# A change to a kernel

A Trainium2 kernel in raw Bass. Each change is traced through the code before it is run; then its result is given, and at the end why.

## The inputs

From the reference program:

~~~python
D_MODEL = 1024
BATCH = 1
SEQ = 512
DEPTH = 2
N_EVEN = (DEPTH + 1) // 2
N_ODD = DEPTH // 2
NORM_EPS = 1e-6
SSD_HEAD_DIM = 64
SSD_HEADS = 16
SSD_GROUPS = 2
SSD_HEADS_PER_GROUP = SSD_HEADS // SSD_GROUPS
SSD_STATE = 128
SSD_CHUNK = 128
CONV_WIDTH = 4
D_SSM = SSD_HEADS * SSD_HEAD_DIM
CONV_DIM = D_SSM + 2 * SSD_GROUPS * SSD_STATE
GLA_HEADS = 4
GLA_KEY_DIM = D_MODEL // 2
GLA_VAL_DIM = D_MODEL
GLA_HEAD_K = GLA_KEY_DIM // GLA_HEADS
GLA_HEAD_V = GLA_VAL_DIM // GLA_HEADS
GLA_GATE_RANK = 16
GLA_GATE_NORM = 16.0
GLA_CHUNK = 64
IN_SIZES = (D_SSM, CONV_DIM, SSD_HEADS, GLA_KEY_DIM, GLA_KEY_DIM, GLA_VAL_DIM, GLA_VAL_DIM, GLA_GATE_RANK)
IN_COLS = sum(IN_SIZES)
MIX_WIDTH = D_SSM + GLA_VAL_DIM
MLA_HEADS = 16
MLA_NOPE = 64
MLA_ROPE = 32
MLA_V = 64
MLA_Q_RANK = 384
MLA_KV_RANK = 256
ROPE_THETA = 10000.0
ATTN_BLOCK = 128
FFN_HIDDEN = -(-(8 * D_MODEL) // (3 * 256)) * 256
DEPTH_2 = 1
HG_HEADS = 8
HG_DK = 128
HG_DV = 128
HG_CHUNK = 64
RET_HEADS = 4
def setup_inputs(seed=0):
    out = dict(first_inputs(seed))
    for name, value in second_inputs(seed + 1).items():
        if name != "x":
            out[name + "_2"] = value
    return out
def setup_inputs(seed=0):
    import zlib
    import numpy as np
    out = dict(_drawn_inputs(seed))
    spreads = {}
    factors = {'ssd_norm': 2.933,
     'gla_norm': 3.985,
     'mix_norm_odd': 5.926,
     'q_lora_norm': 8.0,
     'kv_lora_norm': 6.973,
     'q_nope_norm': 8.0,
     'q_rope_norm': 8.0,
     'k_nope_norm': 8.0,
     'k_rope_norm': 8.0,
     'norm_mix_w_2': 3.226,
     'hg_norm_w_2': 24.043,
     'norm_ffn_w_2': 27.424,
     'final_norm_w_2': 7.752}
    for name, (base, spread) in spreads.items():
        noise = np.random.default_rng([zlib.crc32(name.encode()), seed]).standard_normal(out[name].shape)
        drawn = base * np.exp(spread * noise) if base else spread * noise
        out[name] = jnp.asarray(drawn.astype(out[name].dtype))
    for name, factor in factors.items():
        out[name] = (out[name] * factor).astype(out[name].dtype)
    return out
~~~

## The kernel

This version passes the check below. Parts that the changes do not touch are left out, as marked.

~~~python
import math
from contextlib import ExitStack, nullcontext
import numpy as np
import concourse.bass as bass
from concourse import mybir
F32 = mybir.dt.float32
F32R = mybir.dt.float32r
I32 = mybir.dt.int32
U32 = mybir.dt.uint32
ALU = mybir.AluOpType
ACT = mybir.ActivationFunctionType
AX = mybir.AxisListType
# ... lines 13 to 16 left out
NCH = T // P
# ... lines 18 to 41 left out
def const_table():
# ... lines 43 to 54 left out
    for name, top, low in (("q_sum_even", 1.5, 3.0), ("q_sum_odd", 3.0, 1.5)):
        out[name] = np.where(s[None, :] < 64, top, low).astype(f) * out["ones64"]
# ... lines 57 to 89 left out
for _k, _v in const_table().items():
# ... lines 91 to 1059 left out
        S = c.sb(ctx, "state", [P, NG, CARRY, T])
# ... lines 1061 to 1268 left out
        S = c.sb(ctx, "S", [P, 2, CARRY, P])
# ... lines 1270 to 1639 left out
        S = c.sb(ctx, "S", [P, 2, 3, W])
# ... lines 1641 to 1998 left out
                    low(0, 2)
                    low(0, 3)
                    with pool.Fori(1, pairs) as p:
                        for m in range(4):
                            low(p, m)
                    pool.wait_ge(c.lo_done.sem, c.lo_done.at(2 + 2 * HT))
                    pool.sem_inc(c.lo_done.sem, 2)
                    pool.wait_ge(c.hi_done.sem, c.hi_done.at(2 * HT + 1))
                    pool.tensor_tensor(c.w_lo[:, 0:DW], c.ring[:, 0:DW], c.w_hi[:, 0:DW].bitcast(F32), ALU.subtract
                                       ).then_inc(c.lo_done.sem, 1)
                @block.tensor
                def _(pe):
                    def tile(m, k):
                        w0 = (2 * (m % 2) + m // 2) * D
                        at = slice(w0 + k * P, w0 + (k + 1) * P)
                        return passes(pe, c.ps[:, (m + 2) % 4, :], c.w_hi[:, at], c.w_lo[:, at], hh(k), hl(k), k == 0, k == DT - 1)
                    def piece(p, m):
                        w0 = slice((2 * (m % 2) + m // 2) * D, (2 * (m % 2) + m // 2 + 1) * D)
                        pe.wait_ge(c.hi_done.sem, c.hi_done.at(1 + m) + p * 4)
                        pe.wait_ge(c.bank_free.sem, c.bank_free.at(1 + m // 2) + p * 2)
                        mm = low_last(c, pe, c.ps[:, (m + 2) % 4, :], c.w_hi[:, w0], c.w_lo[:, w0], hh, hl, DT, True, True,
                                      c.lo_done.at(3 + m) + p * 4)
                        mm.then_inc(c.piece_free.sem, 1)
                    pe.wait_ge(c.lo_done.sem, c.lo_done.at(3))
                    for k in range(DT):
                        x_in.ready(pe, k)
                        mm = tile(0, k)
                    mm.then_inc(c.piece_free.sem, 1)
                    pe.wait_ge(c.lo_done.sem, c.lo_done.at(4))
                    for k in range(DT):
                        if k == DT // 2:
                            x_in.sum(pe)
                        mm = tile(1, k)
                    mm.then_inc(c.piece_free.sem, 1)
                    piece(0, 2)
                    piece(0, 3)
                    with pe.Fori(1, pairs) as p:
                        for m in range(4):
                            piece(p, m)
                @block.vector
                def _(dve):
                    dve.wait_ge(c.rstd_done.sem, c.rstd_done.at(1))
                    with dve.Fori(0, pairs) as p:
                        for r in range(2):
                            i = p * 2 + r
                            tile = lambda t: t[:, bass.ds(i, 1), :].rearrange("p a t -> p (a t)")
                            gate_bank, up_bank = (2 * r + 2) % 4, (2 * r + 3) % 4
                            dve.wait_ge(c.piece_free.sem, c.piece_free.at(5) + i * 2)
                            dve.tensor_tensor(gate[:, r, :], c.ps[:, gate_bank, :], c.r[:], ALU.mult).then_inc(c.c_ready.sem, 1)
                            dve.wait_ge(c.piece_free.sem, c.piece_free.at(6) + i * 2)
                            dve.tensor_tensor(up[:, r, :], c.ps[:, up_bank, :], c.r[:], ALU.mult).then_inc(c.d_ready.sem, 1)
                            dve.wait_ge(c.act_done.sem, c.act_done.at(1) + i)
                            dve.wait_ge(c.d_ready.sem, c.d_ready.at(1) + i)
                            dve.tensor_tensor(gate[:, r, :], gate[:, r, :], up[:, r, :], ALU.mult).then_inc(c.a_ready.sem, 1)
                            dve.wait_ge(c.a_ready.sem, c.a_ready.at(1) + i)
                            dve.tensor_copy(tile(hid_hi), gate[:, r, :]).then_inc(c.b_ready.sem, 1)
                            dve.wait_ge(c.b_ready.sem, c.b_ready.at(1) + i)
                            dve.tensor_tensor(tile(hid_lo), gate[:, r, :], tile(hid_hi).bitcast(F32), ALU.subtract
                                              ).then_inc(c.bank_free.sem, 1)
                    dve.wait_ge(c.bank_free.sem, c.bank_free.at(HT + 2))
        x_in.close(False)
        c.slot0_loaded.close(16 * HT)
        c.slot1_loaded.close(16 * HT)
        c.hi_done.close(2 * HT)
        c.lo_done.close(2 * HT + 2)
        c.piece_free.close(2 * HT + 2)
        c.act_done.close(HT)
        c.a_ready.close(HT)
        c.b_ready.close(HT)
        c.c_ready.close(HT)
        c.d_ready.close(HT)
        c.bank_free.close(HT)
        c.started = (2, 1)
        x_out = Input(c, ctx, weight)
        linear(c, d[f"w_down{layer}"], HT, DT, lambda k: hid_hi[:, k, :], lambda k: hid_lo[:, k, :], c.xT, add=True,
               makes=x_out, then=then, run=run, head=False, bank0=2, ahead=ahead)
    return x_out
HEADS = 16
MATS = ("ones64", "ones32", "swap", "future", "q_sum_even", "q_sum_odd")
TRIG = ("q_trig_even", "q_trig_odd")
def latent_attention(c, then, q, oq, x_in, run):
    nc, d = c.nc, c.dram
    hh, hl = (lambda k: c.h_hi[:, k, :]), (lambda k: c.h_lo[:, k, :])
    items = [(h, i) for h in range(HEADS) for i in range(NCH)]
    ni = len(items)
    pieces = [d["w_dqkv"][m] for m in range(3)] + [d["w_uk"]] + [d["w_uq"][m] for m in range(4)] + [d["w_uv"]]
    np_ = len(pieces)
    used = [2, 4, 6, 14, 18, 22, 26, 30, 38]
    loaded = (c.slot0_loaded, c.slot1_loaded)
    with ExitStack() as ctx:
        tally = c.tally
        mats_loaded, trig_loaded = tally("mats_loaded"), tally("trig_loaded")
        made, kept, tiles_read = tally("made"), tally("kept"), tally("tiles_read")
        lat_squared, lat_summed, lat_log, lat_rs = (
            tally("lat_squared"), tally("lat_summed"), tally("lat_log"), tally("lat_rs"))
        lat_normed, lat_high, lat_split = tally("lat_normed"), tally("lat_high"), tally("lat_split")
        rope_swapped, rope_turned, rope_made, rope_copied = (
            tally("rope_swapped"), tally("rope_turned"), tally("rope_made"), tally("rope_copied"))
        k_squared, k_summed, k_log, k_rs, k_normed = (
            tally("k_squared"), tally("k_summed"), tally("k_log"), tally("k_rs"), tally("k_normed"))
        q_squared, q_summed, q_log, q_rs, q_normed = (
            tally("q_squared"), tally("q_summed"), tally("q_log"), tally("q_rs"), tally("q_normed"))
        scored, masked, max_made, exp_done = tally("scored"), tally("masked"), tally("max_made"), tally("exp_done")
        turned, turn_kept, weighed = tally("turned"), tally("turn_kept"), tally("weighed")
        inverted, o_kept, o_turned, o_high, o_low = (
            tally("inverted"), tally("o_kept"), tally("o_turned"), tally("o_high"), tally("o_low"))
        key = c.sb(ctx, "k_heads", [P, HEADS, T])
        v = c.sb(ctx, "v", [P, NCH, D])
        trigs = c.sb(ctx, "q_trig", [P, 2, T])
        spare = c.sb(ctx, "spare", [P, T])
        mats = c.sb(ctx, "mats", [P, len(MATS), P])
        nm = c.sb(ctx, "neg_max", [P, 4])
        sm = c.sb(ctx, "row_sum", [P, 8])
        mat = {name: mats[:, m, :] for m, name in enumerate(MATS)}
        lat = v[:].rearrange("p j (a t) -> p (j a) t", t=T)
        kv_hi, kv_lo = c.h_hi[:, 3:5, :], c.h_lo[:, 3:5, :]
        cos, sin, rot = lat[:, 6, :], lat[:, 7, :], q[:, 7, :]
        tail = c.ring[:, PARTS - T:PARTS]
        q_sq = [lat[:, k, :] for k in (0, 1, 3, 4, 5, 7)] + [tail, spare[:]]
        probs = [c.ring[:, at:at + T] for at in (2 * T, 3 * T, SLOT + 2 * T)]
        turns = [tail, spare[:]]
        heads_out = [trigs[:, s, :].rearrange("p (i n) -> p i n", i=NCH) for s in range(2)]
        def kept_at(x):
            return kept.at(x + 1 if x < 6 else 2 * x - 4 if x < 14 else x + 9)
        def split_at(p):
            return c.lo_done.at(3 + p)
        with nullcontext(run) as block:
            @block.sync
            def _(sp):
                at = CONST_AT[MATS[0]][0]
                sp.wait_ge(c.bank_free.sem, c.bank_free.at(2))
                sp.wait_ge(c.squares_added.sem, c.squares_added.at(DT - 1))
                sp.dma_start(mats[:].rearrange("p m n -> p (m n)"), d["consts"][:, at:at + len(MATS) * P]
                             ).then_inc(mats_loaded.sem, 16)
                for p in range(2, np_):
                    if p == 4:
                        for dst, name in ((cos, "mla_cos"), (sin, "mla_sin"), (trigs[:, 0, :], TRIG[0]), (trigs[:, 1, :], TRIG[1])):
                            sp.dma_start(dst, c.const(name)).then_inc(trig_loaded.sem, 16)
                    s = p % 2
                    sp.wait_ge(c.lo_done.sem, split_at(p - 2))
                    sp.dma_start(c.ring[:, s * SLOT:s * SLOT + pieces[p].shape[1]], pieces[p]).then_inc(loaded[s].sem, 16)
                for s, piece in enumerate(then):
                    sp.wait_ge(c.lo_done.sem, split_at(np_ - 1))
                    sp.dma_start(c.ring[:, s * SLOT:s * SLOT + piece.shape[1]], piece).then_inc(loaded[s].sem, 16)
            @block.gpsimd
            def _(pool):
                def low(p):
                    at = slice(p % 2 * SLOT, p % 2 * SLOT + pieces[p].shape[1])
                    pool.wait_ge(c.hi_done.sem, c.hi_done.at(p + 1))
                    pool.tensor_tensor(c.w_lo[:, at], c.ring[:, at], c.w_hi[:, at].bitcast(F32), ALU.subtract
                                       ).then_inc(c.lo_done.sem, 1)
                x_in.last_added(pool)
                low_second(c, pool, 2 * D)
                for p in range(2, 6):
                    low(p)
                pool.wait_ge(rope_made.sem, rope_made.at(1))
                pool.wait_ge(c.lo_done.sem, split_at(5))
                for odd, rows in ((0, slice(64, P)), (1, slice(0, 64))):
                    pool.tensor_copy(key[:].rearrange("p (a b) t -> p a b t", b=2)[rows, :, odd, :],
                                     lat[rows, 2:3, :].broadcast_to([64, HEADS // 2, T])).then_inc(rope_copied.sem, 1)
                    pool.wait_ge(rope_copied.sem, rope_copied.at(odd + 1))
                for p in range(6, np_):
                    low(p)
                pool.wait_ge(c.lo_done.sem, split_at(np_ - 1))
                pool.sem_inc(c.lo_done.sem, 2)
                for s, piece in enumerate(then):
                    at = slice(s * SLOT, s * SLOT + piece.shape[1])
# ... lines 2166 to 2169 left out
            def _(pe):
# ... lines 2171 to 2220 left out
                def query_sum(h):
                    if h < 4:
                        pe.wait_ge(k_normed.sem, k_normed.at(2 * (h + 5)))
                    else:
                        pe.wait_ge(q_normed.sem, q_normed.at(h - 3))
                    pe.wait_ge(q_squared.sem, q_squared.at(h + 1))
                    pe.matmul(c.ps[:, 4 + h % 4, :], mat[("q_sum_even", "q_sum_odd")[h % 2]], q_sq[h % 8],
                              start=True, stop=True).then_inc(q_summed.sem, 1)
                def value(o):
                    if o == 0:
                        pe.wait_ge(c.lo_done.sem, split_at(8))
                    pe.wait_ge(kept.sem, kept_at(26 + o))
                    tt = slice(o % 4 * P, (o % 4 + 1) * P)
                    for k in range(2):
                        at = slice((o // 4 * 2 + k) * T, (o // 4 * 2 + k + 1) * T)
                        mm = passes(pe, c.ps[:, o % 4, :], kv_hi[:, k, tt], kv_lo[:, k, tt], c.w_hi[:, at], c.w_lo[:, at],
                                    k == 0, k == 1)
                    mm.then_inc(made.sem, 1)
                def score(n):
                    h, i = items[n]
                    if n < 3:
                        pe.wait_ge(kept.sem, kept_at(34 + n))
                    else:
                        pe.wait_ge(exp_done.sem, exp_done.at(n - 2))
                    if i == 0:
                        pe.wait_ge(q_normed.sem, q_normed.at(h + 1))
                    if n == 0:
                        pe.wait_ge(k_normed.sem, k_normed.at(HEADS))
                        pe.wait_ge(rope_copied.sem, rope_copied.at(2))
                    pe.matmul(c.ps[:, n % 3, 0:(i + 1) * P], q[:, h, i * P:(i + 1) * P], key[:, h, 0:(i + 1) * P],
                              start=True, stop=True).then_inc(scored.sem, 1)
                def turn(n):
                    i = items[n][1]
                    if n == 0:
                        pe.wait_ge(kept.sem, kept_at(37))
                    if n == 1:
                        pe.wait_ge(q_normed.sem, q_normed.at(HEADS))
                    pe.wait_ge(exp_done.sem, exp_done.at(n + 1))
                    if n >= 2:
                        pe.wait_ge(turn_kept.sem, turn_kept.at(n - 1))
                    for j in range(i + 1):
                        mm = pe.transpose(c.ps[:, 3 + n % 2, j * P:(j + 1) * P], probs[n % 3][:, j * P:(j + 1) * P], c.ident)
                    mm.then_inc(turned.sem, 1)
                def weigh(n):
                    h, i = items[n]
                    pe.wait_ge(turn_kept.sem, turn_kept.at(n + 1))
                    if n >= 2:
                        pe.wait_ge(o_kept.sem, o_kept.at(n - 1))
                    for j in range(i + 1):
                        mm = pe.matmul(c.ps[:, 5 + n % 2, 0:64], turns[n % 2][:, j * P:(j + 1) * P],
                                       v[:, j, 64 * h:64 * h + 64], start=j == 0, stop=j == i)
                    mm.then_inc(weighed.sem, 1)
                def turn_out(k):
                    pe.wait_ge(o_kept.sem, o_kept.at(8 * (k + 1)))
                    if k:
                        pe.wait_ge(o_low.sem, o_low.at(k))
                    for i in range(NCH):
                        mm = pe.transpose(c.ps[:, 7, i * P:(i + 1) * P], heads_out[k % 2][:, i, :], c.ident)
                    mm.then_inc(o_turned.sem, 1)
                def first_latents():
                    pe.wait_ge(c.lo_done.sem, split_at(0))
                    for x in range(2):
                        for k in range(DT):
                            if x == 0:
                                x_in.ready(pe, k)
                            elif k == DT // 2:
                                x_in.sum(pe)
                            at = slice(x * D + k * P, x * D + (k + 1) * P)
                            mm = passes(pe, c.ps[:, x, :], c.w_hi[:, at], c.w_lo[:, at], hh(k), hl(k), k == 0, k == DT - 1)
                        mm.then_inc(made.sem, 1)
                first_latents()
                pe.wait_ge(mats_loaded.sem, mats_loaded.at(16))
                for x in range(2, 6):
                    latent(x)
                    if x == 2:
                        latent_sum(4, c.ones, (0, 1))
                    if x == 3:
                        latent_sum(5, mat["ones32"], (2,))
                for i in range(8):
                    keys(i)
                    if i == 1:
                        latent_sum(6, c.ones, (3, 4, 5))
                    if i == 3:
                        pe.wait_ge(lat_normed.sem, lat_normed.at(3))
                        pe.matmul(c.ps[:, 7, :], mat["swap"], lat[:, 2, :], start=True, stop=True).then_inc(rope_swapped.sem, 1)
                for g in range(4):
                    for r in range(4):
                        if g < 2:
                            key_sum(4 * g + r)
                        else:
                            query_sum(4 * (g - 2) + r)
                    for r in range(4):
                        query(4 * g + r)
                for r in range(4):
                    query_sum(8 + r)
                for o in range(6):
                    value(o)
                for r in range(4):
                    query_sum(12 + r)
                value(6)
                value(7)
                score(0)
                score(1)
                for n in range(ni):
                    if n + 2 < ni:
                        score(n + 2)
                    turn(n)
                    if n:
                        weigh(n - 1)
                    if n % 8 == 3 and n > 8:
                        turn_out(n // 8 - 1)
                weigh(ni - 1)
                turn_out(7)
            @block.scalar
            def _(act):
                def high(p, s, width):
                    at = slice(s * SLOT, s * SLOT + width)
                    act.copy(c.w_hi[:, at], c.ring[:, at]).then_inc(c.hi_done.sem, 1)
                def high_piece(p):
                    s = p % 2
                    act.wait_ge(loaded[s].sem, loaded[s].at(16 * (p // 2 + 1)))
                    act.wait_ge(made.sem, made.at(used[p - 2]))
                    high(p, s, pieces[p].shape[1])
                def latent_square(k):
                    act.wait_ge(kept.sem, kept_at(k))
                    act.activation(q[:, k, :], lat[:, k, :], ACT.Square).then_inc(lat_squared.sem, 1)
                def latent_log(g):
                    act.wait_ge(lat_summed.sem, lat_summed.at(g + 1))
                    act.activation(c.ps[:, 4 + g, :], c.ps[:, 4 + g, :], ACT.Ln, bias=c.eps[:],
                                   scale=1.0 / (256, 32, 384)[g]).then_inc(lat_log.sem, 1)
                def latent_exp(g):
                    act.wait_ge(lat_log.sem, lat_log.at(g + 1))
                    act.activation(c.ps[:, 4 + g, :], c.ps[:, 4 + g, :], ACT.Exp, scale=-0.5).then_inc(lat_rs.sem, 1)
                def latent_high(dst, k, n):
                    act.wait_ge(lat_normed.sem, lat_normed.at(k + 1))
                    act.copy(dst, lat[:, k, :]).then_inc(lat_high.sem, 1)
                def key_square(i):
                    act.wait_ge(made.sem, made.at(7 + i))
                    act.activation(q[:, 8 + i, :], c.ps[:, i % 4, :], ACT.Square).then_inc(k_squared.sem, 1)
                def key_rs(tiles):
                    for i in tiles:
                        act.wait_ge(k_summed.sem, k_summed.at(i + 1))
                        act.activation(c.ps[:, 4 + i % 4, :], c.ps[:, 4 + i % 4, :], ACT.Ln, bias=c.eps[:],
                                       scale=1.0 / 64).then_inc(k_log.sem, 1)
                    for i in tiles:
                        act.wait_ge(k_log.sem, k_log.at(i + 1))
                        act.activation(c.ps[:, 4 + i % 4, :], c.ps[:, 4 + i % 4, :], ACT.Exp, scale=-0.5
                                       ).then_inc(k_rs.sem, 1)
                def query_square(h):
                    act.wait_ge(kept.sem, kept_at(14 + h))
                    if h >= 8:
                        act.wait_ge(q_summed.sem, q_summed.at(h - 7))
                    act.activation(q_sq[h % 8], q[:, h, :], ACT.Square).then_inc(q_squared.sem, 1)
                def query_rs(tiles):
                    for h in tiles:
                        act.wait_ge(q_summed.sem, q_summed.at(h + 1))
                        act.activation(c.ps[:, 4 + h % 4, :], c.ps[:, 4 + h % 4, :], ACT.Ln, bias=c.eps[:]
                                       ).then_inc(q_log.sem, 1)
                    for h in tiles:
                        act.wait_ge(q_log.sem, q_log.at(h + 1))
                        act.activation(c.ps[:, 4 + h % 4, :], c.ps[:, 4 + h % 4, :], ACT.Exp, scale=-0.5
                                       ).then_inc(q_rs.sem, 1)
                def exp(n):
                    i = items[n][1]
                    act.wait_ge(max_made.sem, max_made.at(n + 1))
                    if n >= 3:
                        act.wait_ge(turned.sem, turned.at(n - 2))
                    act.activation(probs[n % 3][:, 0:(i + 1) * P], c.ps[:, n % 3, 0:(i + 1) * P], ACT.Exp,
                                   bias=nm[:, n % 4:n % 4 + 1], accum_out=sm[:, n % 8:n % 8 + 1]).then_inc(exp_done.sem, 1)
                def keep_turn(n):
                    i = items[n][1]
                    act.wait_ge(turned.sem, turned.at(n + 1))
                    if n >= 2:
                        act.wait_ge(weighed.sem, weighed.at(n - 1))
                    act.copy(turns[n % 2][:, 0:(i + 1) * P], c.ps[:, 3 + n % 2, 0:(i + 1) * P]).then_inc(turn_kept.sem, 1)
                def out_high(k):
                    act.wait_ge(o_turned.sem, o_turned.at(k + 1))
                    act.copy(oq[:, 2 * k, :], c.ps[:, 7, :]).then_inc(o_high.sem, 1)
                act.preload_act_table_set(LOG_AND_EXP)
                x_in.last_squares(act)
                split_second(c, act, 2 * D, 0)
                x_in.root(act)
                latent_square(0)
                latent_square(1)
                high_piece(2)
                latent_square(2)
                latent_log(0)
                high_piece(3)
                latent_square(3)
                latent_log(1)
                latent_exp(0)
                latent_exp(1)
                latent_square(4)
                act.wait_ge(tiles_read.sem, tiles_read.at(1))
                for k in range(2):
                    latent_high(kv_hi[:, k, :], k, k)
                latent_square(5)
                high_piece(4)
                for i in range(4):
                    key_square(i)
                latent_log(2)
                latent_exp(2)
                key_square(4)
                key_square(5)
                for k in range(3):
                    latent_high(hh(k), 3 + k, 2 + k)
                key_square(6)
                key_square(7)
                for g in range(4):
                    high_piece(5 + g)
                    if g < 2:
                        key_rs(range(4 * g, 4 * g + 4))
                    else:
                        query_rs(range(4 * (g - 2), 4 * (g - 2) + 4))
                    for r in range(4):
                        query_square(4 * g + r)
                query_rs(range(8, 12))
                query_rs(range(12, 16))
                exp(0)
                exp(1)
                for n in range(ni):
                    keep_turn(n)
                    if n + 2 < ni:
                        exp(n + 2)
                    if n in (4, 6):
                        s = n // 2 - 2
                        act.wait_ge(loaded[s].sem, loaded[s].at(16 * ((np_ + 1 - s) // 2 + 1)))
                        act.wait_ge(made.sem, made.at(38))
                        high(np_ + s, s, then[s].shape[1])
                    if n % 8 == 4 and n > 8:
                        out_high(n // 8 - 1)
                out_high(7)
            @block.vector
            def _(dve):
                ch = Chain(c.dve_chain, dve)
                def keep(x, dst, bank):
                    dve.wait_ge(made.sem, made.at(x + 1))
                    dve.tensor_copy(dst, c.ps[:, bank, :]).then_inc(kept.sem, 1)
                def keep_latent(x):
                    dve.wait_ge(made.sem, made.at(x + 1))
                    dve.tensor_tensor(lat[:, x, :], c.ps[:, x % 2, :], c.r[:], ALU.mult).then_inc(kept.sem, 1)
                def latent_norm(k):
                    name, col, g = (("kv_lora_norm", 0, 0), ("kv_lora_norm", 1, 0), ("k_rope_norm", 0, 1),
                                    ("q_lora_norm", 0, 2), ("q_lora_norm", 1, 2), ("q_lora_norm", 2, 2))[k]
                    dve.wait_ge(kept.sem, kept_at(k))
                    dve.wait_ge(lat_rs.sem, lat_rs.at(g + 1))
                    dve.scalar_tensor_tensor(lat[:, k, :], lat[:, k, :], c.col(name, col), c.ps[:, 4 + g, :],
                                             ALU.mult, ALU.mult).then_inc(lat_normed.sem, 1)
                def latent_low(dst, hi, k, n):
                    dve.wait_ge(lat_high.sem, lat_high.at(n + 1))
                    dve.tensor_tensor(dst, lat[:, k, :], hi.bitcast(F32), ALU.subtract).then_inc(lat_split.sem, 1)
                def keep_keys(i):
                    dve.wait_ge(k_squared.sem, k_squared.at(i + 1))
                    dve.tensor_copy(key[0:64, 2 * i, :], c.ps[0:64, i % 4, :]).then_inc(kept.sem, 1)
                    dve.tensor_copy(key[64:P, 2 * i + 1, :], c.ps[64:P, i % 4, :]).then_inc(kept.sem, 1)
                def norm_keys(i):
                    dve.wait_ge(kept.sem, kept_at(6 + i))
                    dve.wait_ge(k_rs.sem, k_rs.at(i + 1))
                    for odd, rows in ((0, slice(0, 64)), (1, slice(64, P))):
                        t = key[rows, 2 * i + odd, :]
                        at = COL_AT["k_nope_norm"][0]
                        dve.scalar_tensor_tensor(t, t, c.cols[rows, at:at + 1], c.ps[rows, 4 + i % 4, :],
                                                 ALU.mult, ALU.mult).then_inc(k_normed.sem, 1)
                def keep_query(h):
                    dve.wait_ge(made.sem, made.at(15 + h))
                    dve.tensor_tensor(q[:, h, :], c.ps[:, h % 4, :], trigs[:, h % 2, :], ALU.mult
                                      ).then_inc(kept.sem, 1)
                def norm_query(h):
                    dve.wait_ge(kept.sem, kept_at(14 + h))
                    dve.wait_ge(q_rs.sem, q_rs.at(h + 1))
                    dve.scalar_tensor_tensor(q[:, h, :], q[:, h, :], c.col(("q_norm_even", "q_norm_odd")[h % 2]),
                                             c.ps[:, 4 + h % 4, :], ALU.mult, ALU.mult).then_inc(q_normed.sem, 1)
                def keep_value(o):
                    keep(30 + o, v[:, o % 4, o // 4 * T:(o // 4 + 1) * T], o % 4)
                def top(n, beside=None):
                    i = items[n][1]
                    dve.wait_ge(scored.sem, scored.at(n + 1))
                    block_ = c.ps[:, n % 3, i * P:(i + 1) * P]
                    dve.tensor_tensor(block_, block_, mat["future"], ALU.add).then_inc(masked.sem, 1)
                    if beside is not None:
                        invert(beside)
                    dve.wait_ge(masked.sem, masked.at(n + 1))
                    dve.reduce_max(nm[:, n % 4:n % 4 + 1], c.ps[:, n % 3, 0:(i + 1) * P], AX.X, negate=True
                                   ).then_inc(max_made.sem, 1)
                def invert(n):
                    s = sm[:, n % 8:n % 8 + 1]
                    dve.wait_ge(exp_done.sem, exp_done.at(n + 1))
                    dve.reciprocal(s, s).then_inc(inverted.sem, 1)
                def keep_out(n):
                    h, i = items[n]
                    dve.wait_ge(inverted.sem, inverted.at(n + 1))
                    dve.wait_ge(weighed.sem, weighed.at(n + 1))
                    k = h // 2
                    if n % 8 == 0 and k >= 2:
                        dve.wait_ge(o_turned.sem, o_turned.at(k - 1))
                    dve.tensor_scalar(heads_out[k % 2][:, i, h % 2 * 64:h % 2 * 64 + 64], c.ps[:, 5 + n % 2, 0:64],
                                      sm[:, n % 8:n % 8 + 1], None, ALU.mult).then_inc(o_kept.sem, 1)
                def out_low(k):
                    dve.wait_ge(o_high.sem, o_high.at(k + 1))
                    dve.tensor_tensor(oq[:, 2 * k + 1, :], c.ps[:, 7, :], oq[:, 2 * k, :].bitcast(F32), ALU.subtract
                                      ).then_inc(o_low.sem, 1)
                dve.wait_ge(c.rstd_done.sem, c.rstd_done.at(1))
                for x in range(4):
                    keep_latent(x)
                for k in range(3):
                    latent_norm(k)
                keep_latent(4)
                for k in range(2):
                    latent_low(kv_lo[:, k, :], kv_hi[:, k, :], k, k)
                keep_latent(5)
                for i in range(4):
                    keep_keys(i)
                for k in range(3):
                    latent_norm(3 + k)
                keep_keys(4)
                keep_keys(5)
                for k in range(3):
                    latent_low(hl(k), hh(k), 3 + k, 2 + k)
                keep_keys(6)
                keep_keys(7)
                dve.wait_ge(trig_loaded.sem, trig_loaded.at(64))
                dve.wait_ge(rope_swapped.sem, rope_swapped.at(1))
                dve.tensor_tensor(rot, c.ps[:, 7, :], sin, ALU.mult).then_inc(rope_turned.sem, 1)
                ch.link(dve.tensor_tensor(lat[:, 2, :], lat[:, 2, :], cos, ALU.mult))
                dve.wait_ge(rope_turned.sem, rope_turned.at(1))
                dve.tensor_tensor(lat[:, 2, :], lat[:, 2, :], rot, ALU.add).then_inc(rope_made.sem, 1)
                for h in range(4):
                    keep_query(h)
                for i in range(4):
                    norm_keys(i)
                for g in range(1, 4):
                    for r in (0, 2):
                        keep_query(4 * g + r)
                        keep_query(4 * g + r + 1)
                        if g == 1:
                            norm_keys(4 + r)
                            norm_keys(5 + r)
                        else:
                            norm_query(4 * (g - 2) + r)
                            norm_query(4 * (g - 2) + r + 1)
                for r in (0, 2):
                    keep_value(r)
                    keep_value(r + 1)
                    norm_query(8 + r)
                    norm_query(9 + r)
                for o in range(4, 8):
                    keep_value(o)
                for h in range(12, 16):
                    norm_query(h)
                top(0)
                top(1)
                for n in range(ni):
                    if n + 2 < ni:
                        top(n + 2, n - 2 if n >= 2 else None)
                    elif n >= 2:
                        invert(n - 2)
                    if n >= 2:
                        keep_out(n - 2)
                    if n % 8 == 5 and n > 8:
                        out_low(n // 8 - 1)
                for n in (ni - 2, ni - 1):
                    invert(n)
                    keep_out(n)
                out_low(7)
                dve.wait_ge(o_low.sem, o_low.at(8))
                ch.close()
    c.hi_done.close(np_)
    c.lo_done.close(np_ + 2)
    c.slot0_loaded.close(16 * ((np_ + 1) // 2))
    c.slot1_loaded.close(16 * (np_ // 2))
    x_in.close(False)
    c.bank_free.close(2)
    c.started = (2, 2)
def mla(c, x_in, run, joint):
    d = c.dram
    with ExitStack() as ctx:
        q = c.sb(ctx, "q_heads", [P, HEADS, T])
        oq = c.over(q, "o_heads", [P, HEADS, T], F32R)
        latent_attention(c, first_pieces(d["w_o"]), q, oq, x_in, run)
        run = joint.pop_all()
        run.close()
        x_out = Input(c, ctx, lambda k: c.col("ffn_norm1", k))
        block = joint.enter_context(c.nc.Block())
        linear(c, d["w_o"], DT, DT, lambda k: oq[:, 2 * k, :], lambda k: oq[:, 2 * k + 1, :], c.xT, add=True,
               makes=x_out, then=first_gate_up(d, 1), run=block, ahead=4)
    return x_out, block
def forget_gates(c, f, F, lower):
    def bounds(act):
        act.wait_ge(c.a_ready.sem, c.a_ready.at(2))
        act.activation(lower[:, 0:16], lower[:, 0:16], ACT.Exp).then_inc(c.b_ready.sem, 1)
    def sigmoid(k):
        return lambda act: act.activation(f[:, k, :], f[:, k, :], ACT.Sigmoid).then_inc(c.act_done.sem, 1)
    def vector(dve):
        ch = Chain(c.dve_chain, dve)
        a0, a1 = COL_AT["lb0"][0], COL_AT["lb1"][0]
        lb0, lb1 = c.cols[:, a0:a0 + 8], c.cols[:, a1:a1 + 8]
        ch.link(dve.tensor_tensor(lower[:, 16:24], lb0, lb1, ALU.max))
        dve.tensor_tensor(lower[:, 0:8], lb0, lower[:, 16:24], ALU.subtract).then_inc(c.a_ready.sem, 1)
        dve.tensor_tensor(lower[:, 8:16], lb1, lower[:, 16:24], ALU.subtract).then_inc(c.a_ready.sem, 1)
        dve.wait_ge(c.b_ready.sem, c.b_ready.at(1))
        ch.link(dve.tensor_tensor(lower[:, 8:16], lower[:, 0:8], lower[:, 8:16], ALU.add))
        ch.link(dve.reciprocal(lower[:, 8:16], lower[:, 8:16]))
        ch.link(dve.tensor_tensor(lower[:, 0:8], lower[:, 0:8], lower[:, 8:16], ALU.mult))
        ch.link(dve.tensor_scalar(lower[:, 8:16], lower[:, 0:8], -1.0, 1.0, ALU.mult, ALU.add))
        for k in range(8):
            dve.wait_ge(c.act_done.sem, c.act_done.at(k + 1))
            dve.tensor_scalar(F[:, k, :], f[:, k, :], lower[:, 8 + k:9 + k], lower[:, k:k + 1],
                              ALU.mult, ALU.add).then_inc(c.dve_done.sem, 1)
        for k in range(8):
            dve.wait_ge(c.dve_done.sem, c.dve_done.at(k + 1))
            dve.tensor_scalar(f[:, k, :], F[:, k, :], -1.0, 1.0, ALU.mult, ALU.add).then_inc(c.d_ready.sem, 1)
        dve.wait_ge(c.d_ready.sem, c.d_ready.at(8))
        ch.close()
    return vector, [bounds] + [sigmoid(k) for k in range(8)]
class Rotary:
    def __init__(self, c, ctx, qk):
        self.c, self.qk = c, qk
        self.cos = c.sb(ctx, "cos", [P, T])
        self.sin = c.sb(ctx, "sin", [P, T])
        self.decay = c.sb(ctx, "gammas", [P, 4, T])
        self.tmp = c.sb(ctx, "rotary", [P, 2, T])
        self.trig_loaded, self.decay_loaded = c.tally("trig_loaded"), c.tally("gammas_loaded")
        self.by_sin, self.by_cos, self.turned = c.tally("by_sin"), c.tally("by_cos"), c.tally("turned")
        self.loads = ([(self.cos[:], c.const("ret_cos"), self.trig_loaded), (self.sin[:], c.const("ret_sin"), self.trig_loaded)]
                      + [(self.decay[:, h, :], c.const(f"ret_decay{h}"), self.decay_loaded) for h in range(4)])
    def vector(self, dve):
        dve.wait_ge(self.trig_loaded.sem, self.trig_loaded.at(32))
        self.turn(dve, range(4))
    def rest(self, dve):
        self.turn(dve, range(4, 8))
        dve.wait_ge(self.turned.sem, self.turned.at(16))
    def turn(self, dve, pairs):
        tmp = self.tmp
        for n in pairs:
# ... lines 2655 to 2969 left out
def peer_stream(c, hh, hl, out):
    nc, d = c.nc, c.dram
    w = d["w_peer_q"]
    with ExitStack() as ctx:
# ... lines 2974 to 3007 left out
        top = c.sb(ctx, "largest", [P, 32])
# ... lines 3009 to 3051 left out
        with nc.Block() as block:
# ... lines 3053 to 3428 left out
            def _(dve):
# ... lines 3430 to 3487 left out
                ch.link(dve.tensor_copy(top[:], heads[:, :, 0]))
                dve.tensor_tensor(heads, heads, top[:].unsqueeze(2).broadcast_to([P, 32, K16]), ALU.subtract
# ... lines 3490 to 3609 left out
def layout(i):
# ... lines 3611 to 3679 left out
    return {k: np.ascontiguousarray(v) for k, v in out.items()}
def kernel(**inputs):
# ... lines 3682 to 3684 left out
    arrays = {f"in_{k}": v for k, v in layout({k: np.asarray(v) for k, v in inputs.items()}).items()}
    dram = {k[3:]: nc.dram_tensor(k, v.shape, mybir.dt.from_np(v.dtype), kind="ExternalInput").ap()
            for k, v in arrays.items()}
# ... lines 3688 to 3696 left out
~~~

## The check

Each version is built for the chip and then run in the instruction-level simulator with its race detector on. The run must end, and the outputs must be finite and agree with the reference within bounds. A version can fail by a data race, a semaphore race, a deadlock, NaN or inf, wrong values, a read of memory that it has not written, or a refusal by the build. The simulator fills memory that was never written with NaN and refuses most reads of bytes that still belong to an earlier tile. The race detector takes semaphore waits and drains, with what follows from them, as order. Queue order serves between TensorE's matmuls and transposes, except in the row-tile case below; on another engine it does not order a compute instruction's write after an earlier compute instruction's read, whatever the distance. It also counts as data races, when nothing orders them, two engines on one PSUM bank and 32-partition quadrant, reads included; two matmuls from different row tiles of one tiling mode into one bank and quadrant; and two Pool instructions in which different Q7 cores both read or both write the same 16 partitions, the cores being counted from each operand's start partition. A wait on an engine's compute instruction covers its earlier compute instructions. Most reads of SBUF or PSUM bytes last written under another tensor's name are refused, padding included.

## Change 1, to the kernel above

~~~diff
--- before.py
+++ after.py
@@ -2311,16 +2311,19 @@
                             query_sum(4 * (g - 2) + r)
                     for r in range(4):
                         query(4 * g + r)
+                value(0)
+                value(1)
                 for r in range(4):
                     query_sum(8 + r)
-                for o in range(6):
+                for o in range(2, 7):
                     value(o)
-                for r in range(4):
-                    query_sum(12 + r)
-                value(6)
+                score(0)
+                query_sum(12)
+                query_sum(13)
+                score(1)
+                query_sum(14)
+                query_sum(15)
                 value(7)
-                score(0)
-                score(1)
                 for n in range(ni):
                     if n + 2 < ni:
                         score(n + 2)
@@ -2435,8 +2438,9 @@
                     for r in range(4):
                         query_square(4 * g + r)
                 query_rs(range(8, 12))
-                query_rs(range(12, 16))
                 exp(0)
+                query_rs(range(12, 14))
+                query_rs(range(14, 16))
                 exp(1)
                 for n in range(ni):
                     keep_turn(n)
@@ -2563,12 +2567,14 @@
                     keep_value(r + 1)
                     norm_query(8 + r)
                     norm_query(9 + r)
-                for o in range(4, 8):
-                    keep_value(o)
+                keep_value(4)
+                keep_value(5)
+                top(0)
+                keep_value(6)
+                top(1)
+                keep_value(7)
                 for h in range(12, 16):
                     norm_query(h)
-                top(0)
-                top(1)
                 for n in range(ni):
                     if n + 2 < ni:
                         top(n + 2, n - 2 if n >= 2 else None)
~~~

### Trace

1. Hunks, in order.
   - PE: `value(0)` and `value(1)` (banks 0, 1) move before `query_sum(8..11)` (banks 4-7). `value(2..6)` follow, then `score(0)`, `query_sum(12)`, `query_sum(13)`, `score(1)`, `query_sum(14)`, `query_sum(15)`, `value(7)`. Semaphores: `made`, `q_summed`, `scored`.
   - ACT: `exp(0)` moves before the square-root work of heads 12-15, which is split into `query_rs(range(12, 14))` and `query_rs(range(14, 16))`. It touches banks 4-7, `probs[0]`, `q_log`, `q_rs`, `exp_done`.
   - DVE: `top(0)` goes between `keep_value(5)` and `keep_value(6)`, and `top(1)` between `keep_value(6)` and `keep_value(7)`; `norm_query(12..15)` then come last. It touches `v`, `nm`, `kept`, `scored`, `max_made`, `q_normed`.

2. Do the counts still name the same events? The increments of `made` come in the order 6 latents, 8 keys, 16 queries, 8 values, so `keep_value(o)` waits `made.at(31 + o)`, and the values still issue 0 to 7. `kept_at(30 + o)` is 39+o and DVE still keeps values in order. `q_summed` still rises by head 0 to 15, and so do `q_log`, `q_rs` and `q_normed`. `scored` and `max_made` go by n. The totals are unchanged.

3. Deadlock? PE `value(0)` waits `split_at(8)`, which needs Pool `low(8)` and so ACT `high_piece(8)`. That one waits `made.at(used[6])` = 26, the queries up to head 11, and PE has issued through `query(15)` by then. `score(0)` waits `kept_at(34)` = 43, value 4, which DVE keeps before `top(0)`. `top(0)` waits `scored` 1, and `score(0)` is behind `value(6)`, which waits `kept_at(32)`, value 2. `query_sum(12)` waits `q_normed.at(9)`, from `norm_query(8)`, already passed on DVE, and `q_squared.at(13)`, from group 3 on ACT. `score(1)` waits value 5. ACT's `exp(0)` waits `max_made` 1, which needs nothing from ACT after `query_rs(8..11)`. `query_sum(15)` waits `q_normed.at(12)`, from `norm_query(11)`. `value(7)` waits `kept_at(33)`, value 3. No cycle appears.

4. PSUM banks: does an early score or value meet a reader? `value(0)` in bank 0 waits `kept_at(26)`, query 12's evacuation; `value(1)` waits query 13's. `score(0)` reuses bank 0 after value 4 is kept, `score(1)` bank 1 after value 5. While `top(0)` works in bank 0, PE uses bank 4, 5, 1, 6, 7 or 3. `query_sum(12)` into bank 4 follows `norm_query(8)`'s read. `turn(0)` in bank 3 waits `kept_at(37)`, value 7; `turn(1)` in bank 4 waits `q_normed.at(HEADS)`. The banks are guarded.

5. SBUF under `v`: which bytes do the kept values take? `lat = v[:].rearrange("p j (a t) -> p (j a) t", t=T)` with D = 2T, so lat index is 2j + a. `keep_value(o)` writes `v[:, o % 4, o // 4 * T:...]`, lat index 2(o%4) + o//4:
   - o = 0 → lat 0, 1 → lat 2, 2 → lat 4, 3 → lat 6,
   - o = 4 → lat 1, 5 → lat 3, 6 → lat 5, 7 → lat 7.

   `q_sq = [lat[:, k, :] for k in (0, 1, 3, 4, 5, 7)] + [tail, spare[:]]` shares this storage. The squares of heads 8-13 lie in lat 0, 1, 3, 4, 5, 7; heads 14 and 15 use tail and spare. So each keep must come after the `query_sum` that reads its slice.

6. `keep_value(0)` against `query_sum(8)`, both on lat 0. Is the write ordered after the read? The write is `dve.tensor_copy(dst, c.ps[:, bank, :])` behind `made.at(31)`, which `value(0)`'s last matmul raises. Before the change PE issued `query_sum(8..11)` ahead of `value(0)`, so that wait covered the reads. Now `query_sum(8)` is issued after `value(1)`. A wait covers only earlier PE instructions, so `made` 31 says nothing of it.

7. Could another DVE wait supply the order? Just before `keep_value(0)` DVE runs `keep_query(14)`, `keep_query(15)`, `norm_query(6)`, `norm_query(7)`. The last waits `q_rs.at(8)`, which covers sums up to head 7. The first DVE wait that implies `q_summed` 9 is in `norm_query(8)`, `q_rs.at(9)`, after `keep_value(0)` and `keep_value(1)`. In the other direction, `query_sum(8)` waits only `q_normed.at(5)` and `q_squared.at(9)`, both of which precede the keep. Neither access is ordered with the other: PE reads lat 0 while DVE may write it. The Trainium skill's big-picture page says the engines run in parallel and unsynced access to the same memory is a hazard. This is a data race on every schedule as far as ordering goes.

8. The remaining keeps. `keep_value(1)` writes lat 2, which no square uses; Pool's rope copies of it precede `low(8)` through the `rope_copied` waits and so precede `value(0)`. `keep_value(2)` on lat 4 follows `query_sum(11)` by PE order through `made` 33; values 4 and 5, on lat 1 and lat 3, follow `query_sum(9)` and `query_sum(10)` likewise.

9. `keep_value(6)` on lat 5, which head 12's squares occupy: its wait is `made.at(37)`, from `value(6)`. The DVE wait before it, `scored` 1 in `top(0)`, comes from `score(0)`. Both are issued before `query_sum(12)`, the reader of lat 5. Before the change, `query_sum(12..15)` preceded `value(6)`. A second unordered pair of the same kind. `keep_value(7)` on lat 7 is different: `query_sum(13)` is ahead of `value(7)`, and `made` 38 covers it.

10. `exp(0)` into `probs[0]`, ring columns 2T to 3T: could it hit the unsplit w_uv piece in slot 0? `low(8)` finished before `value(0)`, through `split_at(8)`, and `max_made` 1 follows from `score(0)` behind it. That closes for the piece. `keep_turn(0)` overwrites tail after `turned` 1, and `turn(0)` is behind `query_sum(14)` on PE; spare follows in the same way. No operand is new in kind, so legality and space are as they were.

11. Weighing: semaphore counts, banks and liveness hold. Two write-after-read pairs lost their order, met in this sequence: `keep_value(0)` against `query_sum(8)` on lat 0, then `keep_value(6)` against `query_sum(12)` on lat 5. Wrong values would need the copy actually to win; the missing order needs no such timing. The forecast is a data race, first on the `v` slice shared with `q_sq[0]`.

Verdict before the run: it fails with a data race (chance of passing: 3 in 100).

### Result

The version failed with a data race.

~~~text
RaceCondition: Single-core race (core 0)
WRITE(v_61) without proper synchronization with prior op READ(v_61) which is PE instruction #3736, but this WRITE is only synchronized with PE instructions through #3729.
Prior Instruction I-5464 :  PE Matmult wait:S[acum_stored_2]>=25 out=[dt.float32@ps_set+2048:[[4096, 128], [1, 512]]] in=[dt.float32@v_61_set:[[4096, 128], [1, 512]], dt.float32@mats_64_set+512:[[768, 128], [1, 128]]] start_tensor_calc=True stop_tensor_calc=True tile_size=(128, 128) tile_position=(0, 0)  update:S[keep_loaded_1]++1
Current Instruction I-7081 : DVE TensorCopy wait:S[decay_loaded0_3]>=55 out=[dt.float32@v_61_set:[[4096, 128], [1, 512]]] in=[dt.float32@ps_set:[[4096, 128], [1, 512]]]  update:S[carried_loaded_7]++1
~~~

## Trying a fix

Steps 6 and 7 found it: the message's PE read of `v_61` offset 0 into `ps_set+2048` is `query_sum(8)`; the DVE TensorCopy is `keep_value(0)`, ordered only through #3729, short of #3736. Step 9's pair is mended too. `keep_value` must wait on `q_summed`, preserving the changed PE order.

~~~diff
--- before.py
+++ after.py
@@ -2496,4 +2496,6 @@
                                              c.ps[:, 4 + h % 4, :], ALU.mult, ALU.mult).then_inc(q_normed.sem, 1)
                 def keep_value(o):
+                    if o in (0, 6):
+                        dve.wait_ge(q_summed.sem, q_summed.at(9 if o == 0 else 13))
                     keep(30 + o, v[:, o % 4, o // 4 * T:(o // 4 + 1) * T], o % 4)
                 def top(n, beside=None):
~~~

Counts 9 and 13 of `q_summed` come from the matmuls that read lat 0 and lat 5, so both copies follow them. The new risk is a cycle: `query_sum(8)` needs `norm_query(4)` and its square, `query_sum(12)` needs `norm_query(8)` and its square, all of which precede the respective keeps. Value 4 is kept before `score(0)`, so PE reaches head 12. No increment or total changes. A pass is likely; an overlooked pair is the remaining risk. Chance of passing: 93 in 100.

The patched version passed the check.

The run confirms that the patched order passes; it was not run on a chip. The patch cures the fault and keeps the changed PE order; the two copies, with the DVE work queued behind them, now follow those two sums. The second wait, for `keep_value(6)`, was not tested alone. Issuing `query_sum(8)` before `value(0)` and `query_sum(12)` before `value(6)` on PE is another place to mend.

## Why change 1 failed

The deciding rule is the check's: a wait on an engine's compute instruction covers its earlier compute instructions, and this read is a later one. Before the change, `query_sum(8 + r)` stood ahead of `value(0)` on PE, so `made.at(31)` covered the read.

Values on a chip could be wrong: a copy that wins gives head 8's sum value data in place of squares.

The trace in hindsight. The forecast was right. Steps 5 to 7 decided it, and the result settles that pair, head 8 on lat 0.

The second fault, in step 9, agrees with the code but was not run to a message; the check stopped at the first. The patched version orders it through the wait for `q_summed` 13 before `keep_value(6)`.

To carry over. When instructions are reordered on an engine, as the matmul groups on PE are here, list for each wait on that engine the earlier accesses it used to cover. Then check buffers that share storage, as `q_sq` and `v` do here, for an access whose only order after an earlier one was such a wait, where the increment now comes from an instruction ahead of that earlier access and no other wait orders the two.
